# A change to a kernel

A Trainium2 kernel in raw Bass. Each change is traced through the code before it is run; then its result is given, and at the end why.

## The inputs

From the reference program:

~~~python
D_MODEL = 1024
BATCH = 1
SEQ = 256
DEPTH = 2
MIX_WIDTH = D_MODEL
N_MIXERS = 4
GROUP_WIDTH = MIX_WIDTH // N_MIXERS
N_GROUP_HEADS = 4
HEAD_DIM = GROUP_WIDTH // N_GROUP_HEADS
SHORT_CONV_WIDTH = 3
CHUNK = 128
IDX_HEADS = 4
IDX_DIM = 64
TOPK_MAX = 256
CONF_CONV_WIDTH = 31
Q_BLOCK = 128
ROPE_THETA = 10000.0
FFN_HIDDEN = -(-8 * D_MODEL // (3 * 256)) * 256
NORM_EPS = 1e-6
LN_EPS = 1e-5
NEG = -1e30
SPLIT_SIZES = (GROUP_WIDTH, GROUP_WIDTH, GROUP_WIDTH,
               GROUP_WIDTH, GROUP_WIDTH,
               GROUP_WIDTH, GROUP_WIDTH, GROUP_WIDTH,
               IDX_HEADS * IDX_DIM, IDX_DIM, IDX_HEADS,
               GROUP_WIDTH, GROUP_WIDTH)
IN_COLS = sum(SPLIT_SIZES)
DEPTH_2 = 1
GRID_W = 64
CTX_LEN = 256
D_MIX = D_MODEL
D_MLSTM = D_MIX // 2
MLSTM_HEADS = 4
MLSTM_DH = D_MLSTM // MLSTM_HEADS
QKV_BLOCK = 4
N_QKV_BLOCKS = D_MLSTM // QKV_BLOCK
CONV_K = 3
D_FOURIER = D_MIX - D_MLSTM
FOURIER_GROUPS = 4
D_IN_PROJ = 2 * D_MLSTM + D_FOURIER
def setup_inputs(seed=0):
    out = dict(first_inputs(seed))
    for name, value in second_inputs(seed + 1).items():
        if name != "x":
            out[name + "_2"] = value
    return out
def setup_inputs(seed=0):
    import zlib
    import numpy as np
    out = dict(_drawn_inputs(seed))
    spreads = {}
    factors = {'gmlp_ln_b': 3.81,
     'b_conf': 3.083,
     'g_post_ffn_2': 4.79,
     'mlstm_norm_w_2': 2.848,
     'b_router_group_2': 2.685,
     'b_router_expert_2': 5.661}
    for name, (base, spread) in spreads.items():
        noise = np.random.default_rng([zlib.crc32(name.encode()), seed]).standard_normal(out[name].shape)
        drawn = base * np.exp(spread * noise) if base else spread * noise
        out[name] = jnp.asarray(drawn.astype(out[name].dtype))
    for name, factor in factors.items():
        out[name] = (out[name] * factor).astype(out[name].dtype)
    return out
~~~

## The kernel

This version passes the check below. Parts that the changes do not touch are left out, as marked.

~~~python
from contextlib import ExitStack
import numpy as np
import concourse.bass as bass
from concourse import mybir
F32, F32R, I32 = mybir.dt.float32, mybir.dt.float32r, mybir.dt.int32
ALU = mybir.AluOpType
ACT = mybir.ActivationFunctionType
AX = mybir.AxisListType
P = 128
T = 256
NT = T // P
D = 1024
KD = D // P
DEPTH = 2
G = 256
H = 4
HD = G // H
TOPK = 64
SHORT, LONG = 3, 31
FFN = 2816
FB = 256
NFB = FFN // FB
# ... lines 23 to 29 left out
DH = MW // MH
# ... lines 31 to 37 left out
C_GMIX, C_GFFN, C_SHORT = 0, KD, 2 * KD
# ... lines 39 to 41 left out
N_PRM = C_BS + H
C2_PREMIX, C2_PREFFN, C2_CONV = 0, KD, 2 * KD
C2_CONVB = C2_CONV + 3 * MH
C2_NORM, C2_SKIP, C2_C = C2_CONVB + MH, C2_CONVB + 2 * MH, C2_CONVB + 3 * MH
C2_IG, C2_FG = C2_C + 2 * KD, C2_C + 2 * KD + 1
# ... lines 47 to 55 left out
K_ONES = K_BEFORE + P
N_CONST = K_ONES + P
IN_COLS = {"vqi": 512, "kwi": 68, "dadg": 512, "qk": 512, "guv": 512, "abac": 512, "ah": 256}
# ... lines 59 to 64 stand in the diff
class Banks:
    def __init__(self):
        self.count, self.at = [0] * 8, {}
    def add(self, bank, *names, times=1):
        for name in names:
            self.at[name] = (bank, self.count[bank])
            self.count[bank] += times
def layer_banks():
    b = Banks()
    for bank, name in [
# ... lines 75 to 80 left out
    ]:
        b.add(bank, name)
    b.add(4, "gu0", times=NFB)
    b.add(5, "gu1", times=NFB)
# ... lines 85 to 145 left out
class Results:
    def __init__(self, filled, drained, plan, base):
        self.filled, self.drained, self.plan, self.base = filled, drained, plan, base
    def index(self, name, i):
        bank, n = self.plan.at[name]
        return bank, self.base[bank] + n + i
    def room(self, eng, name, i=0):
        bank, n = self.index(name, i)
        eng.wait_ge(self.drained[bank], n + 1)
    def done(self, ins, name):
        ins.then_inc(self.filled[self.plan.at[name][0]], 1)
    def ready(self, eng, name, i=0):
        bank, n = self.index(name, i)
        eng.wait_ge(self.filled[bank], n + 1)
    def moved(self, ins, name):
        ins.then_inc(self.drained[self.plan.at[name][0]], 1)
    def arrived(self, eng, name, i=0):
        bank, n = self.index(name, i)
        eng.wait_ge(self.drained[bank], n + 2)
HIDDEN_T, CHOSEN_T6 = (0, 1, 3, 4), {1: 2, 3: 5}
PIECES, CHOSEN_T7 = ((0, 1), (2, 3), (5, 6), (7, 8)), {1: 4, 3: 9}
def f32(ap):
    return ap.bitcast(F32)
def settle(eng, passed):
    eng.sem_inc(passed, 1)
class Steps:
    def __init__(self, eng, sem, base):
        self.eng, self.sem, self.base, self.n = eng, sem, base, 0
    def did(self, ins):
        self.n += 1
        ins.then_inc(self.sem, 1)
        return self.n
    def need(self, n):
        self.eng.wait_ge(self.sem, self.base + n)
    def then(self, ins):
        self.need(self.did(ins))
def build(nc, a, out):
    ctx = ExitStack()
    with ctx:
        placed = {}
        def sb(name, shape):
            placed[name] = -(-nc.sbuf_base // 32) * 32
            return ctx.enter_context(nc.sbuf_tensor(name, shape, F32))
        def rounded_place(name, of, at, *shape):
            return nc.alloc_sbuf_tensor_at(name, [P, *shape], F32R, offset=placed[of] + 4 * at)
        def sem(name):
            return ctx.enter_context(nc.semaphore(name))
        bank = [ctx.enter_context(nc.psum_tensor(f"bank{n}", [P, 512], F32)) for n in range(8)]
        blocks_w = sb("blocks_w", [P, 2, BLOCK])
# ... lines 195 to 197 left out
        prm = sb("prm", [P, N_PRM])
        prm2 = sb("prm2", [P, N_PRM2])
        x = sb("x", [P, NT, D])
        hT = sb("hT", [P, KD, T])
        hC = sb("hC", [P, KD, T])
        yT = sb("yT", [P, KD, T])
# ... lines 204 to 208 left out
        scratch = sb("scratch", [P, N_SCRATCH])
        class Region:
            def __init__(self, mem, size, at=0):
                self.mem, self.size, self.at = mem, size, at
            def take(self, *shape):
                n = int(np.prod(shape))
                v = self.mem[:, self.at:self.at + n]
                self.at += n
                assert self.at <= self.size, (self.at, self.size)
                names = "abcd"[:len(shape)]
                if len(shape) == 1:
                    return v
                return v.rearrange(f"p ({' '.join(names)}) -> p {' '.join(names)}",
                                   **{k: s for k, s in zip(names[1:], shape[1:])})
        ident = const[:, K_ID:K_ID + P]
        cos2 = const[:, K_COS:K_COS + 2 * HD].rearrange("p (t d) -> p t d", t=NT)
        sin2 = const[:, K_SIN:K_SIN + 2 * HD].rearrange("p (t d) -> p t d", t=NT)
# ... lines 226 to 235 stand in the diff
        va = lay.take(NT, G)
        ra, rb = lay.take(5, HD), lay.take(5, HD)
        ga, gc = lay.take(8, HD), lay.take(8, HD)
        ri = lay.take(NT, 6, HD)
        riT = lay.take(3, T)
        rqT = lay.take(4, T)
        rel_at = lay.at
        rel = [lay.take(H, P), lay.take(H, T)]
        score = [lay.take(P), lay.take(T)]
        work = [lay.take(P), lay.take(T)]
        sel = [lay.take(P), lay.take(T)]
        mx = lay.take(NT, 8)
        cpad = lay.take(2, LONG - 1 + T)
# ... lines 249 to 255 stand in the diff
        conv_n = conv
        rq = xn[:, :, 0:512].rearrange("p t (h d) -> p t h d", h=8)
        acs, sig = xn[:, :, 512:768], xn[:, :, 768:1024]
        chy = sig
        zz = hC[:, :, :].rearrange("p k t -> p (k t)")
        zq = zz[:, 0:1024].rearrange("p (t c) -> p t c", t=NT)
# ... lines 262 to 269 stand in the diff
        cb_at = again.at
        xmp = again.take(MH, 2, CTX + 2)
        actT = again.take(MH, S2)
# ... lines 273 to 277 left out
        xn2 = again.take(NT, D)
        ft_at = again.at
        fT = again.take(4, T)
        w_rt = again.take(KD, NG + NE)
# ... lines 282 to 285 left out
        logit, expert_l, pick1, pick2 = (again.take(NT, NG + NE) for _ in range(4))
        gd, ge, gsel = (again.take(NT, NG) for _ in range(3))
# ... lines 288 to 315 left out
        pos = yT[:, :, :].rearrange("p k t -> p (k t)").rearrange("p (t d) -> p t d", t=NT)
        szT = hC[:, 0:4, :]
        u_rows = hC[:, 4:8, :].rearrange("p k t -> p (k t)").rearrange("p (t c) -> p t c", t=NT)
        w3 = Region(m[:, 3, :], 4096)
# ... lines 320 to 322 left out
        E = Region(m[:, 2, :], 4096).take(2, 2, 4, T)
        flat = blocks_w[:, :, :].rearrange("p s n -> p (s n)")
        modrow = flat[0:2, 0:NMOD * D]
        gpost = flat[0:2, NMOD * D:(NMOD + 2) * D]
        wide = Region(flat, 2 * BLOCK)
        qkvT = wide.take(3, MH, S2)
        vtok = wide.take(4, MH, DH + 1)
        gi, gf, gx, cum, rr, rmax = (wide.take(S2) for _ in range(6))
        filled = [sem(f"filled{n}") for n in range(8)]
        drained = [sem(f"drained{n}") for n in range(8)]
        dve_step, pool_step, passed = sem("dve_step"), sem("pool_step"), sem("passed")
# ... lines 334 to 340 stand in the diff
        ri_ready, rq_ready, ws_ready = sem("ri_ready"), sem("rq_ready"), sem("ws_ready")
        score_ready, score_masked = sem("score_ready"), sem("score_masked")
        sel_ready, sel_masked = sem("sel_ready"), sem("sel_masked")
        conv_ready, var_ready, norm_rstd = sem("conv_ready"), sem("var_ready"), sem("norm_rstd")
        v_norm, v_ready = sem("v_norm"), sem("v_ready")
# ... lines 346 to 352 stand in the diff
        h_var, h_rstd, hn_ready, y_ready = sem("h_var"), sem("h_rstd"), sem("hn_ready"), sem("y_ready")
        g_diff, g_exp, e_diff, e_exp, comb_ready = (sem("g_diff"), sem("g_exp"), sem("e_diff"), sem("e_exp"),
                                                    sem("comb_ready"))
        piece_in = [sem(f"piece{n}_in") for n in range(4)]
        chosen_ready, choice_ready, table_ready = sem("chosen_ready"), sem("choice_ready"), sem("table_ready")
        hi_ready, lo_ready = sem("hi_ready"), sem("lo_ready")
        xg_moved, xg_rounded, hidden_rounded = sem("xg_moved"), sem("xg_rounded"), sem("hidden_rounded")
        slot_ready, y_rounded, y_zero = sem("slot_ready"), sem("y_rounded"), sem("y_zero")
        out_ready, out_stored = sem("out_ready"), sem("out_stored")
        block = ctx.enter_context(nc.Block())
# ... lines 363 to 365 left out
        B1, B0 = NFB // 2, (NFB + 1) // 2
        @block.sync
        def _(sp):
            for t in range(NT):
                sp.dma_start(x[:, t, :], a["x"][t * P:(t + 1) * P, :]).then_inc(x_in, 16)
            sp.dma_start(const[:, :], a["const"]).then_inc(const_in, 16)
            with sp.Fori(0, DEPTH) as l:
                res = layer_results(l)
# ... lines 374 to 381 stand in the diff
                sp.dma_start(wsT.rearrange("p h n -> p (h n)"), a["w_s"][bass.ds(l, 1)]
                             .rearrange("a p n -> p (a n)")).then_inc(prm_in, 16)
# ... lines 384 to 387 left out
                sp.dma_start(m[:, 3, :], w_in("guv")).then_inc(m_in[3], 16)
                src = w_in("abac")
# ... lines 390 to 416 stand in the diff
            sp.wait_ge(block_used[1], B1 * DEPTH + 1)
            sp.dma_start(gpost, a["g_post"].partition_broadcast(2)).then_inc(rows_in, 16)
            sp.wait_ge(filled[3], DEPTH * LAY.count[3])
            sp.dma_start(modrow, a["b_ada"].partition_broadcast(2)).then_inc(rows_in, 16)
            sp.dma_start(yT[:, :, :].rearrange("p k t -> p (k t)"), a["pos"]).then_inc(pos_in, 16)
# ... lines 422 to 427 left out
            with sp.Fori(1, 3) as i:
                for s in range(4):
                    src = a["w_ada"][bass.ds(i, 1), s].rearrange("a p n -> p (a n)")
# ... lines 431 to 470 left out
        @block.tensor
        def _(pe):
            def chain(out_, pairs, first=True, last=True):
                for n, (lhsT, rhs) in enumerate(pairs):
# ... lines 475 to 480 stand in the diff
                def to(job):
                    return bank[LAY.at[job][0]]
                def transposes(name, ready):
                    for t in range(NT):
                        pe.wait_ge(xn_ready, ready + t)
                        for b in range(2):
                            job = f"{name}_{t}{b}"
# ... lines 488 to 492 left out
                def token_job(name, w, t):
                    job, cols = f"{name}{t}", w.shape[2]
                    res.room(pe, job)
                    res.done(chain(to(job)[:, 0:cols], [(hT[:, k, t * P:(t + 1) * P], w[:, k, :]) for k in range(KD)]), job)
# ... lines 497 to 614 left out
                for job, t, u in (("pT0", 0, 0), ("pT1a", 1, 0), ("pT1b", 1, 1)):
                    pe.wait_ge(exp_ready, 8 * l + 4 * t + 4)
                    res.room(pe, job)
                    for h in range(H):
                        ins = pe.transpose(to(job)[:, h * P:(h + 1) * P], lg[t][:, h, u * P:(u + 1) * P], ident)
                    res.done(ins, job)
                for t in range(NT):
# ... lines 622 to 625 left out
                    for h in range(H):
                        ins = chain(to(job)[:, h * HD:(h + 1) * HD],
# ... lines 628 to 632 left out
                    res.arrived(pe, f"av{t}")
                    ins = mixed_rows("ycT", 1, t)
                res.done(ins, "ycT")
# ... lines 636 to 674 stand in the diff
                    down(0, 0, 2 * r + 2)
                down(0, 1, NFB - 1, last=True)
            def to(job):
                return bank[SEC.at[job][0]]
            pe.wait_ge(silu_c, 1)
            with pe.Fori(0, 3) as i:
                for s in range(4):
                    pe.wait_ge(m_in[s], 16 * DEPTH * (2 if s < 2 else 1) + 16 * i + 16)
                    sec.room(pe, f"ada{s}", i)
                    w = m[:, s, :].rearrange("p (k n) -> p k n", k=KD)
                    sec.done(chain(bank[s][0:2, :], [(cs[:, k, :], w[:, k, :]) for k in range(KD)]), f"ada{s}")
# ... lines 686 to 688 left out
            for n, row in enumerate((0, 1, 3, 4)):
                for k in range(KD):
                    ins = pe.transpose(to("modT")[:, 2 * (KD * n + k):2 * (KD * n + k) + 2],
                                       modrow[:, row * D + k * P:row * D + (k + 1) * P], ident[0:2, 0:2])
            sec.done(ins, "modT")
            pe.wait_ge(gate_rows, 2)
# ... lines 695 to 847 left out
            for t in range(NT):
                sec.room(pe, f"rt{t}")
                sec.done(chain(to(f"rt{t}")[:, 0:NG + NE], [(hT[:, k, t * P:(t + 1) * P], w_rt[:, k, :]) for k in range(KD)]),
                         f"rt{t}")
            pe.wait_ge(chosen_ready, 1)
            sec.room(pe, "rank")
            before, ones = const[:, K_BEFORE:K_BEFORE + P], const[:, K_ONES:K_ONES + P]
# ... lines 855 to 867 stand in the diff
                    pairs = [(xn_p[:, t, k * P:(k + 1) * P], choice[:, side, t, :]) for t in range(NT) for xn_p in (xn_h, xn_l)]
                    for n, (lhsT, rhs) in enumerate(pairs):
                        ins = pe.matmul(bank_[:, kk * T:(kk + 1) * T], lhsT, rhs, start=n == 0, stop=n == 3)
# ... lines 871 to 876 left out
            def scatter(i, first=False, last=False):
                for n in range(4):
                    t, c = n // 2, n % 2
                    if first:
                        sec.room(pe, f"ye{n}")
                    for part in range(2):
                        ins = pe.matmul(bank[n][:, :], choice_t[:, i, t * P:(t + 1) * P],
                                        y2[:, part, c * 512:(c + 1) * 512], start=first and part == 0,
# ... lines 885 to 887 left out
            def expert_pass(q, i, final=False):
                p, side = QUAD * q + i, i // 2
                more = not (final and i >= 2)
                for kind, name in enumerate(("eG", "eU")):
# ... lines 892 to 899 left out
                    wh, wl = (v.rearrange("p (k n) -> p k n", k=KD) for v in (w_h[:, kind, :], w_l[:, o, :]))
# ... lines 901 to 925 left out
                for c, name in enumerate(("eD0", "eD1")):
                    sec.room(pe, name, 2 * p)
                    pairs = []
# ... lines 929 to 958 left out
        def _(act):
            act.wait_ge(x_in, 16 * NT)
            with act.Fori(0, DEPTH) as l:
                res = layer_results(l)
                def to(job):
                    return bank[LAY.at[job][0]]
# ... lines 965 to 1002 left out
                copy("ybT", yT[:, 2:4, :], to("ybT")[:, :].rearrange("p (k t) -> p k t", k=2))
                res.ready(act, "cnT")
                for g in range(2):
                    ins = act.activation(yT[:, 6 + g, :], to("cnT")[:, g * T:(g + 1) * T], ACT.Silu,
                                         scale=prm[:, C_LNG + g:C_LNG + g + 1], bias=prm[:, C_LNB + g:C_LNB + g + 1])
                res.moved(ins, "cnT")
                for t in range(NT):
                    act.wait_ge(lg_ready, 2 * l + t + 1)
                    for h in range(H):
                        act.activation(lg[t][:, h, :], lg[t][:, h, :], ACT.Exp, scale=HD ** -0.5, bias=nms[:, t, h:h + 1],
                                       accum_out=rsum[:, t, h:h + 1]).then_inc(exp_ready, 1)
                for job, dst in (("pT0", pT0), ("pT1a", pT1[:, 0]), ("pT1b", pT1[:, 1])):
                    res.ready(act, job)
# ... lines 1016 to 1027 stand in the diff
                sec.ready(act, job)
                sec.moved(act.activation(dst, src, ACT.Copy), job)
            act.wait_ge(drained[3], DEPTH * LAY.count[3] + 1)
            act.wait_ge(prm2_in, 16)
            act.activation(cs.rearrange("p k r -> p r k"), prm2[:, C2_C:C2_C + 2 * KD].rearrange("p (r k) -> p r k", r=2),
                           ACT.Silu).then_inc(silu_c, 1)
# ... lines 1034 to 1037 left out
            for n, (src, o) in enumerate(((ctx_x, 2), (x, 0))):
# ... lines 1039 to 1052 left out
            act.wait_ge(mod_ready, 1)
# ... lines 1054 to 1086 left out
            for h in range(MH):
                sec.ready(act, f"rb{h}")
                for d in range(2):
                    for c in range(4):
                        lo = P if (d, c) == (0, 3) else 0
                        hi = P if (d, c) == (1, 2) else T
# ... lines 1093 to 1116 left out
            def rounded(q, c):
                act.wait_ge(piece_in[c % 4], 16 * (3 * q + c // 4) + 16)
                for j in range(4):
                    at = slice(j * 1024, (j + 1) * 1024)
                    act.activation(w_h[:, c % 3, at], m[:, c % 4, at], ACT.Copy).then_inc(hi_ready, 1)
# ... lines 1122 to 1134 left out
            def expert_pass(q, i, final=False):
# ... lines 1136 to 1146 left out
                act.activation(aT2[:, 0].rearrange("p j s -> p (j s)"), to("e6")[:, :], ACT.Copy).then_inc(hidden_rounded, 1)
# ... lines 1148 to 1157 left out
                if more and i % 2:
                    for n, name in enumerate(("e6", "e7")):
                        choices(name, (i + 1 + n) % QUAD, p + 1 + n)
            for c in range(4):
                sec.ready(act, f"first{c}")
                gathered(to(f"first{c}"), 0, c, c)
# ... lines 1164 to 1166 left out
            with act.Fori(0, NE // QUAD) as q:
# ... lines 1168 to 1171 left out
                for i in range(QUAD):
                    expert_pass(NE // QUAD, i, final=True)
            result_squares("ye")
        @block.vector
        def _(dve):
            dve.memset(half[:, :], -0.5).then_inc(half_ready, 1)
            dve.memset(cpad[:, :, 0:LONG - 1], 0.0).then_inc(pads_ready, 1)
            dve.wait_ge(pads_ready, 1)
            dve.wait_ge(const_in, 16)
            with dve.Fori(0, DEPTH) as l:
                res = layer_results(l)
                S = Steps(dve, dve_step, l * DVE_STEPS)
                def to(job):
                    return bank[LAY.at[job][0]]
                def col(c):
                    return prm[:, c:c + 1]
                def norm(n):
# ... lines 1189 to 1205 stand in the diff
                    hd = HD // 2
                    S.did(dve.tensor_tensor(ra, z5, cos2[:, t, :].unsqueeze(1).to_broadcast([P, 5, HD]), ALU.mult))
                    S.did(dve.tensor_tensor(rb[:, :, 0:hd], z5[:, :, hd:HD],
                                            sin2[:, t, 0:hd].unsqueeze(1).to_broadcast([P, 5, hd]), ALU.mult))
                    S.then(dve.tensor_tensor(rb[:, :, hd:HD], z5[:, :, 0:hd],
                                             sin2[:, t, hd:HD].unsqueeze(1).to_broadcast([P, 5, hd]), ALU.mult))
                    S.then(dve.tensor_tensor(ri[:, t, 0:5, :], ra, rb, ALU.add))
                    dve.tensor_copy(ri[:, t, 5, :], ri[:, t, 4, :]).then_inc(ri_ready, 1)
                res.ready(dve, "da")
                res.arrived(dve, "dg")
                res.moved(dve.tensor_tensor(cpad[:, :, LONG - 1:], to("da")[:, :].rearrange("p (g t) -> p g t", g=2), sig,
                                            ALU.mult), "da")
                res.arrived(dve, "da")
                tap_done = [0, 0]
                def taps(ws):
                    for w in ws:
                        for g in range(2):
                            c, shifted = col(C_LONG + 2 * w + g), cpad[:, g, w:w + T]
# ... lines 1224 to 1228 left out
                            if (w, g) == (LONG - 1, 1):
# ... lines 1230 to 1261 left out
                for t in range(NT):
                    dve.tensor_scalar(sel[t], work[t], TAKEN, 1.0, ALU.is_equal, ALU.subtract).then_inc(sel_ready, 1)
# ... lines 1264 to 1275 left out
                for t in range(NT):
                    dve.tensor_scalar(zg[:, t, G:2 * G], zg[:, t, G:2 * G], bnag[:, t, 0:1], rstd[:, 2 + t:3 + t],
                                      ALU.subtract, ALU.mult).then_inc(v_norm, 1)
# ... lines 1279 to 1299 left out
                for t in range(NT):
# ... lines 1301 to 1306 left out
                    dve.tensor_tensor(yb, yb, zg[:, t, 0:G], ALU.mult).then_inc(yb_ready, 1)
                for t in range(NT):
                    dve.wait_ge(sel_masked, 2 * l + t + 1)
                    nk = (t + 1) * P
                    for job, h0 in ((f"lg{t}a", 0), (f"lg{t}b", 1)):
                        res.ready(dve, job)
                        res.moved(dve.scalar_tensor_tensor(lg[t][:, h0::2, :], sel[t].unsqueeze(1).to_broadcast([P, 2, nk]),
# ... lines 1314 to 1318 left out
                for t in range(NT):
# ... lines 1320 to 1322 left out
                    res.moved(dve.tensor_tensor(ycat[:, t, 1, :].rearrange("p (h d) -> p h d", h=H),
                                                to(f"av{t}")[:, 0:G].rearrange("p (h d) -> p h d", h=H),
                                                rinv[:, t, :].unsqueeze(2).to_broadcast([P, H, HD]), ALU.mult), f"av{t}")
                def add_to_x(name):
                    for n in range(4):
# ... lines 1328 to 1340 stand in the diff
            def to(job):
                return bank[SEC.at[job][0]]
            def copy(job, dst, src):
                sec.ready(dve, job)
                sec.moved(dve.tensor_copy(dst, src), job)
# ... lines 1346 to 1356 left out
            with dve.Fori(0, 3) as i:
                for s in range(4):
                    sec.ready(dve, f"ada{s}", i)
                    part = modrow[:, bass.ds(2048 * i + 512 * s, 512)]
# ... lines 1361 to 1363 left out
            for q in range(2):
                part = modrow[:, (2 + 3 * q) * D:(3 + 3 * q) * D]
                dve.tensor_tensor(part, part, gpost[:, q * D:(q + 1) * D], ALU.mult).then_inc(gate_rows, 1)
# ... lines 1367 to 1374 left out
            ins.then_inc(mod_ready, 1)
# ... lines 1376 to 1417 left out
            def weigh(h):
                dve.wait_ge(e_masked, 4 * h + 4)
                for d in range(2):
                    for n, job in enumerate((f"qk{h}a", f"qk{h}b")):
                        if d == 0:
                            sec.ready(dve, job)
                        part = E[:, h % 2, d, 2 * n:2 * n + 2, :]
# ... lines 1425 to 1430 left out
            def combine(h):
                for d in range(2):
# ... lines 1433 to 1438 left out
                    for t in range(NT):
                        dst = h_rows[:, t, h * DH:(h + 1) * DH]
# ... lines 1441 to 1458 left out
            for n in range(8):
                t, h = n // MH, n % MH
                part = h_rows[:, t, h * DH:(h + 1) * DH]
                ins = dve.tensor_scalar(part, part, bag[:, n, 0:1], rstd[:, n:n + 1], ALU.subtract, ALU.mult)
            ins.then_inc(hn_ready, 1)
            for h in range(MH):
# ... lines 1465 to 1467 left out
                dve.tensor_tensor(yT[:, h, :], hm[:, h, :], szT[:, h, :], ALU.mult).then_inc(y_ready, 1)
# ... lines 1469 to 1480 left out
            def rest_of_piece(q, c):
                for j in range(4):
                    at = slice(j * 1024, (j + 1) * 1024)
                    dve.wait_ge(hi_ready, 48 * q + 4 * c + j + 1)
                    dve.tensor_tensor(w_l[:, c % 4, at], m[:, c % 4, at], f32(w_h[:, c % 3, at]), ALU.subtract).then_inc(lo_ready, 1)
# ... lines 1486 to 1510 left out
            dve.tensor_tensor(gd, logit[:, :, 0:NG], over(t1, NG), ALU.subtract).then_inc(g_diff, 1)
# ... lines 1512 to 1526 left out
            dve.tensor_tensor(t3, t2, t1, ALU.subtract).then_inc(e_diff, 1)
# ... lines 1528 to 1624 left out
        def _(pool):
            for n in range(8):
                pool.sem_inc(drained[n], 1)
            pool.sem_inc(block_used[1], 1)
            pool.wait_ge(half_ready, 1)
            pool.wait_ge(const_in, 16)
            def root(S, dst, src, n, scale, eps, ready):
# ... lines 1632 to 1637 left out
                pool.tensor_tensor(rstd[:, dst:dst + n], v, half[:, 0:n], ALU.pow).then_inc(ready, 1)
            with pool.Fori(0, DEPTH) as l:
# ... lines 1640 to 1658 left out
                for t in range(NT):
                    pool.wait_ge(score_ready, 2 * l + t + 1)
                    settle(pool, passed)
                    part = score[t][:, t * P:(t + 1) * P]
                    pool.affine_select(out=part, in_=part, pattern=[[-1, P]], compare_op=ALU.is_ge, fill=NEG, base=0,
                                       channel_multiplier=1).then_inc(score_masked, 1)
                for t in range(NT):
                    pool.wait_ge(sel_ready, 2 * l + t + 1)
                    settle(pool, passed)
                    part = sel[t][:, t * P:(t + 1) * P]
# ... lines 1669 to 1672 left out
                for t in range(NT):
# ... lines 1674 to 1676 left out
                    pool.tensor_tensor(v, v, lnrow[:, 1, :], ALU.add).then_inc(v_ready, 1)
# ... lines 1678 to 1700 left out
            for h in range(MH):
                sec.arrived(pool, f"rb{h}")
                for d in range(2):
                    for c in (2, 3):
                        part = E[:, h % 2, d, c, (c - 2) * P:(c - 1) * P]
# ... lines 1706 to 1717 left out
            pool.tensor_scalar(y2[:, 0, :], half[:, 0:1].to_broadcast([P, D]), 0.0, None, ALU.mult).then_inc(y_zero, 1)
            pool.tensor_scalar(y2[:, 1, :], half[:, 0:1].to_broadcast([P, D]), 0.0, None, ALU.mult).then_inc(y_zero, 1)
# ... lines 1720 to 1756 left out
def layouts(i):
    cuts = np.cumsum([256] * 9 + [64, 4, 256, 256])[:-1]
    ab, ac, ah, gu, gv, q, k, v, qi, ki, wi, da, dg = np.split(i["w_in"], cuts, axis=2)
# ... lines 1760 to 1811 left out
~~~

## The check

Each version is built for the chip and then run in the instruction-level simulator with its race detector on. The run must end, and the outputs must be finite and agree with the reference within bounds. A version can fail by a data race, a semaphore race, a deadlock, NaN or inf, wrong values, a read of memory that it has not written, or a refusal by the build. The simulator fills memory that was never written with NaN and refuses most reads of bytes that still belong to an earlier tile.

## Change 1, to the kernel above

~~~diff
--- before.py
+++ after.py
@@ -59,6 +59,8 @@
 IN_AT = dict(zip(IN_COLS, np.cumsum([0] + [KD * w for w in IN_COLS.values()])[:-1].tolist()))
 N_IN = KD * sum(IN_COLS.values())
 BLOCK = 3 * KD * FB
+GU = 2 * KD * FB
+SUBS, SUB = 6, BLOCK // 6
 EXPERT = 3 * 4096
 DVE_STEPS, POOL_STEPS = 122, 11
 N_SCRATCH = 13400
@@ -226,10 +228,11 @@
         ccos = const[:, K_CC:K_CC + P]
         nsin = const[:, K_SC:K_SC + P]
         dft = const[:, K_DFT:K_RANK].rearrange("p (t c) -> p t c", t=NT)
-        lay = Region(scratch, N_SCRATCH)
+        lay = Region(scratch, 2 * BLOCK)
         xn = lay.take(NT, D)
-        lnrow = lay.take(2, G)
-        wsT = lay.take(H, P)
+        keep = Region(scratch, N_SCRATCH, 2 * BLOCK)
+        lnrow = keep.take(2, G)
+        wsT = keep.take(H, P)
         zi_at = lay.at
         zi = lay.take(NT, 320)
         wi = lay.take(NT, H)
@@ -249,7 +252,7 @@
         conv = lay.take(2, T)
         ycat = lay.take(NT, 2, G)
         nmx, nms, rsum, rinv = (lay.take(NT, H) for _ in range(4))
-        bnst, bnag = lay.take(4, 6), lay.take(4, 2)
+        bnst, bnag = keep.take(4, 6), keep.take(4, 2)
         again = Region(scratch, N_SCRATCH, rel_at)
         lg = [again.take(H, P), again.take(H, T)]
         chp = Region(scratch, N_SCRATCH, zi_at).take(2, SHORT - 1 + T)
@@ -262,8 +265,12 @@
         zg = zz[:, 1024:2048].rearrange("p (t c) -> p t c", t=NT)
         pT0 = zz[:, 0:512].rearrange("p (h q) -> p h q", h=H)
         pT1 = zz[:, 1024:2048].rearrange("p (s h q) -> p s h q", s=2, h=H)
-        ffn = Region(scratch, N_SCRATCH)
-        sga, aT = ffn.take(2, T), ffn.take(2, T)
+        fw_h = rounded_place("fw_h", "scratch", 0, 2, BLOCK)
+        fw_l = rounded_place("fw_l", "blocks_w", 0, 2, BLOCK)
+        h_h, h_l = rounded_place("h_h", "hT", 0, KD, T), rounded_place("h_l", "hC", 0, KD, T)
+        h_full = hC
+        sga = Region(yT[:, :, :].rearrange("p k t -> p (k t)"), D).take(2, T)
+        a2 = rounded_place("a2", "yT", 2 * T, 2, 2, T)
         again = Region(scratch, N_SCRATCH)
         gb = again.take(2, D)
         modc = again.take(4, KD, 2)
@@ -334,7 +341,8 @@
         const_in, x_in, prm2_in = sem("const_in"), sem("x_in"), sem("prm2_in")
         prm_in, kwi_in, ab_in = sem("prm_in"), sem("kwi_in"), sem("ab_in")
         m_in = [sem(f"m{n}_in") for n in range(4)]
-        block_in = [sem(f"block{n}_in") for n in range(2)]
+        gu_in, down_in = ([sem(f"{w}{n}_in") for n in range(2)] for w in ("gu", "down"))
+        ffn_hi, ffn_lo, h_rounded, h_ready = sem("ffn_hi"), sem("ffn_lo"), sem("h_rounded"), sem("h_ready")
         block_used = [sem(f"block{n}_used") for n in range(2)]
         half_ready, pads_ready = sem("half_ready"), sem("pads_ready")
         ss_ready, rstd_ready, xn_ready = sem("ss_ready"), sem("rstd_ready"), sem("xn_ready")
@@ -346,7 +354,7 @@
         yb_ready, lg_ready, exp_ready, silu_ready = sem("yb_ready"), sem("lg_ready"), sem("exp_ready"), sem("silu_ready")
         rows_in, pos_in, ctx_in, heads_in, router_in = (sem("rows_in"), sem("pos_in"), sem("ctx_in"), sem("heads_in"),
                                                      sem("router_in"))
-        silu_c, mod_ready, mod_rows, gate_rows = sem("silu_c"), sem("mod_ready"), sem("mod_rows"), sem("gate_rows")
+        a_step, silu_c, mod_ready, mod_rows, gate_rows = sem("a_step"), sem("silu_c"), sem("mod_ready"), sem("mod_rows"), sem("gate_rows")
         x_ready, zeros_ready, pre_ready, act_ready = sem("x_ready"), sem("zeros_ready"), sem("pre_ready"), sem("act_ready")
         f_abs, f_log, scan_ready, e_masked, s_ready = (sem("f_abs"), sem("f_log"), sem("scan_ready"), sem("e_masked"),
                                                        sem("s_ready"))
@@ -374,8 +382,8 @@
                 def w_in(name):
                     return a["w_in"][bass.ds(l, 1), :, IN_AT[name]:IN_AT[name] + KD * IN_COLS[name]]\
                         .rearrange("a p n -> p (a n)")
-                def ffn_block(b):
-                    return a["ffn"][bass.ds(l, 1), bass.ds(b, 1)].rearrange("a b p n -> p (a b n)")
+                def ffn_part(b, lo, hi):
+                    return a["ffn"][bass.ds(l, 1), bass.ds(b, 1), :, lo:hi].rearrange("a b p n -> p (a b n)")
                 sp.dma_start(prm[:, :], a["prm"][bass.ds(l, 1)].rearrange("a p n -> p (a n)")).then_inc(prm_in, 16)
                 sp.dma_start(lnrow.rearrange("p r n -> p (r n)"), a["gmlp_ln"][bass.ds(l, 1)]
                              .rearrange("a n -> (a n)").partition_broadcast(P)).then_inc(prm_in, 16)
@@ -390,27 +398,30 @@
                 sp.wait_ge(drained[3], l * LAY.count[3] + 1)
                 sp.dma_start(blocks_w[:, 0, 0:4096], src).then_inc(ab_in, 16)
                 sp.dma_start(blocks_w[:, 0, 4096:6144], w_in("ah")).then_inc(ab_in, 16)
-                src = ffn_block(1)
+                src = ffn_part(1, 0, GU)
                 sp.wait_ge(block_used[1], B1 * l + 1)
-                sp.dma_start(blocks_w[:, 1, :], src).then_inc(block_in[1], 16)
+                sp.dma_start(blocks_w[:, 1, 0:GU], src).then_inc(gu_in[1], 16)
+                sp.dma_start(blocks_w[:, 1, GU:], ffn_part(1, GU, BLOCK)).then_inc(down_in[1], 16)
                 for s, job in ((0, "vqi1"), (1, "qk1")):
                     src = a["w_out"][bass.ds(l, 1), :, s * 4096:(s + 1) * 4096].rearrange("a p n -> p (a n)")
                     res.ready(sp, job)
                     sp.dma_start(m[:, s, :], src).then_inc(m_in[s], 16)
-                src = ffn_block(0)
+                src = ffn_part(0, 0, GU)
                 res.ready(sp, "ah")
                 settle(sp, passed)
-                sp.dma_start(blocks_w[:, 0, :], src).then_inc(block_in[0], 16)
+                sp.dma_start(blocks_w[:, 0, 0:GU], src).then_inc(gu_in[0], 16)
+                sp.dma_start(blocks_w[:, 0, GU:], ffn_part(0, GU, BLOCK)).then_inc(down_in[0], 16)
+                def next_block(b, slot, used):
+                    src = ffn_part(b, 0, GU)
+                    res.ready(sp, "gu1", b - 2)
+                    sp.dma_start(blocks_w[:, slot, 0:GU], src).then_inc(gu_in[slot], 16)
+                    src = ffn_part(b, GU, BLOCK)
+                    sp.wait_ge(block_used[slot], used)
+                    sp.dma_start(blocks_w[:, slot, GU:], src).then_inc(down_in[slot], 16)
                 with sp.Fori(0, B1 - 1) as r:
-                    src = ffn_block(2 * r + 2)
-                    sp.wait_ge(block_used[0], B1 * l + r + 1)
-                    sp.dma_start(blocks_w[:, 0, :], src).then_inc(block_in[0], 16)
-                    src = ffn_block(2 * r + 3)
-                    sp.wait_ge(block_used[1], B1 * l + r + 2)
-                    sp.dma_start(blocks_w[:, 1, :], src).then_inc(block_in[1], 16)
-                src = ffn_block(NFB - 1)
-                sp.wait_ge(block_used[0], B1 * l + B1)
-                sp.dma_start(blocks_w[:, 0, :], src).then_inc(block_in[0], 16)
+                    next_block(2 * r + 2, 0, B1 * l + r + 1)
+                    next_block(2 * r + 3, 1, B1 * l + r + 2)
+                next_block(NFB - 1, 0, B1 * l + B1)
             sp.dma_start(prm2[:, :], a["prm2"]).then_inc(prm2_in, 16)
             for s in range(4):
                 sp.dma_start(m[:, s, :], a["w_ada"][0, s]).then_inc(m_in[s], 16)
@@ -475,6 +486,13 @@
                     ins = pe.matmul(out_, lhsT, rhs, start=first and n == 0, stop=last and n == len(pairs) - 1,
                                     skip_group_check=not (first and last))
                 return ins
+            def split_chain(out_, pairs, first=True, last=True):
+                n = len(pairs)
+                for i, ((xh, xl), (wh, wl)) in enumerate(pairs):
+                    pe.matmul(out_, xh, wh, start=first and i == 0, stop=False, skip_group_check=True)
+                    pe.matmul(out_, xh, wl, start=False, stop=False, skip_group_check=True)
+                    ins = pe.matmul(out_, xl, wh, start=False, stop=last and i == n - 1, skip_group_check=True)
+                return ins
             pe.wait_ge(const_in, 16)
             with pe.Fori(0, DEPTH) as l:
                 res = layer_results(l)
@@ -636,39 +654,43 @@
                 res.arrived(pe, "ycT")
                 out_proj((4, 5), False, True)
                 transposes("tx2", 4 * l + 3)
-                for t in range(NT):
-                    for b in range(2):
-                        res.arrived(pe, f"tx2_{t}{b}")
+                pe.wait_ge(h_ready, 4 * l + 4)
+                def split_by(b, subs):
+                    pe.wait_ge(ffn_lo, SUBS * (NFB * l + b) + subs)
                 def gate_up(slot, j, i):
                     job = f"gu{j}"
                     res.room(pe, job, i)
-                    w = blocks_w[:, slot, 0:4096].rearrange("p (q k n) -> p q k n", q=2, k=KD)
+                    wh, wl = (w[:, 0:GU].rearrange("p (q k n) -> p q k n", q=2, k=KD)[:, :, :, j * P:(j + 1) * P]
+                              for w in (fw_h[:, 1 - slot, :], fw_l[:, slot, :]))
                     for q in range(2):
-                        ins = chain(to(job)[:, q * T:(q + 1) * T],
-                                    [(w[:, q, k, j * P:(j + 1) * P], hT[:, k, :]) for k in range(KD)])
+                        ins = split_chain(to(job)[:, q * T:(q + 1) * T],
+                                          [((wh[:, q, k, :], wl[:, q, k, :]), (h_h[:, k, :], h_l[:, k, :])) for k in range(KD)])
                     res.done(ins, job)
                 def down(slot, j, i, first=False, last=False):
+                    if j == 0:
+                        split_by(i, SUBS)
                     res.arrived(pe, f"gu{j}", i)
                     for n in range(4):
                         t, c = n // 2, n % 2
                         if first:
                             res.room(pe, f"y{n}")
-                        o = 4096 + j * D + c * 512
-                        ins = chain(bank[n][:, :], [(aT[:, j, t * P:(t + 1) * P], blocks_w[:, slot, o:o + 512])], first, last)
+                        o = GU + j * D + c * 512
+                        ins = split_chain(bank[n][:, :], [((a2[:, 0, j, t * P:(t + 1) * P], a2[:, 1, j, t * P:(t + 1) * P]),
+                                                           (fw_h[:, 1 - slot, o:o + 512], fw_l[:, slot, o:o + 512]))], first, last)
                         if last:
                             res.done(ins, f"y{n}")
                     return ins
-                pe.wait_ge(block_in[0], 16 * B0 * l + 16)
+                split_by(0, 4)
                 gate_up(0, 0, 0)
                 gate_up(0, 1, 0)
                 down(0, 0, 0, first=True)
                 with pe.Fori(0, B1) as r:
-                    pe.wait_ge(block_in[1], 16 * B1 * l + 16 * r + 16)
+                    split_by(2 * r + 1, 4)
                     gate_up(1, 0, 2 * r + 1)
                     down(0, 1, 2 * r).then_inc(block_used[0], 1)
                     gate_up(1, 1, 2 * r + 1)
                     down(1, 0, 2 * r + 1)
-                    pe.wait_ge(block_in[0], 16 * B0 * l + 16 * r + 32)
+                    split_by(2 * r + 2, 4)
                     gate_up(0, 0, 2 * r + 2)
                     down(1, 1, 2 * r + 1).then_inc(block_used[1], 1)
                     gate_up(0, 1, 2 * r + 2)
@@ -855,13 +877,6 @@
             chain(to("rank")[:, 0:NE], [(before, chosen[:, 0, :])])
             chain(to("rank")[:, NE:2 * NE], [(ones, chosen[:, 0, :]), (before, chosen[:, 1, :])])
             sec.done(chain(to("rank")[:, 2 * NE:3 * NE], [(ones, chosen[:, t, :]) for t in range(NT)]), "rank")
-            def split_chain(out_, pairs):
-                n = len(pairs)
-                for i, ((xh, xl), (wh, wl)) in enumerate(pairs):
-                    pe.matmul(out_, xh, wh, start=i == 0, stop=False, skip_group_check=True)
-                    pe.matmul(out_, xh, wl, start=False, stop=False, skip_group_check=True)
-                    ins = pe.matmul(out_, xl, wh, start=False, stop=i == n - 1, skip_group_check=True)
-                return ins
             def gather(bank_, side, c):
                 for kk in range(2):
                     k = 2 * c + kk
@@ -1016,12 +1031,34 @@
                     copy(job, dst, to(job)[:, :].rearrange("p (h q) -> p h q", h=H))
                 res.ready(act, "ycT")
                 copy("ycT", yT[:, 4:6, :], to("ycT")[:, :].rearrange("p (k t) -> p k t", k=2))
+                def rounded(slot, r, subs):
+                    if 0 in subs:
+                        act.wait_ge(gu_in[slot], 16 * ((B0, B1)[slot] * l + r + 1))
+                    else:
+                        act.wait_ge(down_in[slot], 16 * ((B0, B1)[slot] * l + r + 1))
+                    for n in subs:
+                        at = slice(n * SUB, (n + 1) * SUB)
+                        act.activation(fw_h[:, 1 - slot, at], blocks_w[:, slot, at], ACT.Copy).then_inc(ffn_hi, 1)
+                rounded(0, 0, range(0, 4))
+                rounded(0, 0, range(4, 6))
                 res.arrived(act, "wo3")
                 squares()
-                with act.Fori(0, NFB) as i:
-                    for j in range(2):
-                        res.ready(act, f"gu{j}", i)
-                        act.activation(sga[:, j, :], to(f"gu{j}")[:, 0:T], ACT.Silu).then_inc(silu_ready, 1)
+                for n in range(4):
+                    t, b = n // 2, n % 2
+                    res.arrived(act, f"tx2_{t}{b}")
+                    part = (slice(None), slice(4 * b, 4 * b + 4), slice(t * P, (t + 1) * P))
+                    act.activation(h_h[part], h_full[part], ACT.Copy).then_inc(h_rounded, 1)
+                def ffn_silu(j, i):
+                    res.ready(act, f"gu{j}", i)
+                    act.activation(sga[:, j, :], to(f"gu{j}")[:, 0:T], ACT.Silu).then_inc(silu_ready, 1)
+                with act.Fori(0, B1) as r:
+                    for s in range(2):
+                        ffn_silu(0, 2 * r + s)
+                        rounded(1 - s, r + s, range(0, 4))
+                        ffn_silu(1, 2 * r + s)
+                        rounded(1 - s, r + s, range(4, 6))
+                for j in range(2):
+                    ffn_silu(j, NFB - 1)
             def to(job):
                 return bank[SEC.at[job][0]]
             def copy(job, dst, src):
@@ -1189,17 +1226,17 @@
                     dve.wait_ge(rstd_ready, 2 * l + n + 1)
                     for t in range(NT):
                         dve.tensor_scalar(xn[:, t, :], x[:, t, :], rstd[:, t:t + 1], None, ALU.mult).then_inc(xn_ready, 1)
-                def gained(name, gain):
-                    for t in range(NT):
-                        for b in range(2):
-                            job = f"{name}_{t}{b}"
-                            res.ready(dve, job)
-                            g = prm[:, gain + 4 * b:gain + 4 * b + 4].unsqueeze(2).to_broadcast([P, 4, P])
-                            res.moved(dve.tensor_tensor(hT[:, 4 * b:4 * b + 4, t * P:(t + 1) * P],
-                                                        to(job)[:, :].rearrange("p (k q) -> p k q", k=4), g, ALU.mult), job)
+                def gained_piece(name, gain, dst, n):
+                    t, b = n // 2, n % 2
+                    job = f"{name}_{t}{b}"
+                    res.ready(dve, job)
+                    g = prm[:, gain + 4 * b:gain + 4 * b + 4].unsqueeze(2).to_broadcast([P, 4, P])
+                    res.moved(dve.tensor_tensor(dst[:, 4 * b:4 * b + 4, t * P:(t + 1) * P],
+                                                to(job)[:, :].rearrange("p (k q) -> p k q", k=4), g, ALU.mult), job)
                 norm(0)
                 dve.wait_ge(prm_in, 48 * l + 48)
-                gained("tx1", C_GMIX)
+                for n in range(4):
+                    gained_piece("tx1", C_GMIX, hT, n)
                 for t in range(NT):
                     res.arrived(dve, f"kwi{t}")
                     z5 = zi[:, t, :].rearrange("p (h d) -> p h d", h=5)
@@ -1328,13 +1365,41 @@
                         res.ready(dve, f"{name}{n}")
                         part = x[:, n // 2, (n % 2) * 512:(n % 2 + 1) * 512]
                         res.moved(dve.tensor_tensor(part, part, bank[n][:, :], ALU.add), f"{name}{n}")
+                def rest_of_block(slot, b, subs):
+                    for n in subs:
+                        at = slice(n * SUB, (n + 1) * SUB)
+                        dve.wait_ge(ffn_hi, SUBS * (NFB * l + b) + n + 1)
+                        dve.tensor_tensor(fw_l[:, slot, at], blocks_w[:, slot, at], f32(fw_h[:, 1 - slot, at]), ALU.subtract)\
+                            .then_inc(ffn_lo, 1)
+                rest_of_block(0, 0, range(0, 4))
                 add_to_x("wo")
                 norm(1)
-                gained("tx2", C_GFFN)
-                with dve.Fori(0, NFB) as i:
-                    for j in range(2):
-                        dve.wait_ge(silu_ready, 2 * NFB * l + 2 * i + j + 1)
-                        res.moved(dve.tensor_tensor(aT[:, j, :], sga[:, j, :], to(f"gu{j}")[:, T:2 * T], ALU.mult), f"gu{j}")
+                rest_of_block(0, 0, range(4, 6))
+                def rest_of_h(n):
+                    t, b = n // 2, n % 2
+                    part = (slice(None), slice(4 * b, 4 * b + 4), slice(t * P, (t + 1) * P))
+                    dve.wait_ge(h_rounded, 4 * l + n + 1)
+                    dve.tensor_tensor(h_l[part], h_full[part], f32(h_h[part]), ALU.subtract).then_inc(h_ready, 1)
+                for n in range(4):
+                    gained_piece("tx2", C_GFFN, h_full, n)
+                    if n:
+                        rest_of_h(n - 1)
+                rest_of_h(3)
+                def ffn_hidden(j, i):
+                    dve.wait_ge(silu_ready, 2 * NFB * l + 2 * i + j + 1)
+                    dve.tensor_tensor(sga[:, j, :], sga[:, j, :], to(f"gu{j}")[:, T:2 * T], ALU.mult).then_inc(a_step, 1)
+                    dve.wait_ge(a_step, 4 * (NFB * l + i) + 2 * j + 1)
+                    dve.tensor_copy(a2[:, 0, j, :], sga[:, j, :]).then_inc(a_step, 1)
+                    dve.wait_ge(a_step, 4 * (NFB * l + i) + 2 * j + 2)
+                    res.moved(dve.tensor_tensor(a2[:, 1, j, :], sga[:, j, :], f32(a2[:, 0, j, :]), ALU.subtract), f"gu{j}")
+                with dve.Fori(0, B1) as r:
+                    for s in range(2):
+                        ffn_hidden(0, 2 * r + s)
+                        rest_of_block(1 - s, 2 * r + s + 1, range(0, 4))
+                        ffn_hidden(1, 2 * r + s)
+                        rest_of_block(1 - s, 2 * r + s + 1, range(4, 6))
+                for j in range(2):
+                    ffn_hidden(j, NFB - 1)
                 add_to_x("y")
                 assert S.n == DVE_STEPS, S.n
             S = Steps(dve, dve_step, DEPTH * DVE_STEPS)
~~~

### Trace

1. The hunks, in order.
- Constants: GU = 2*8*256 = 4096, BLOCK = 6144, SUBS = 6, SUB = 1024.
- Scratch: `lay` is capped at 12288 floats. `lnrow`, `wsT`, `bnst` and `bnag` move to `keep`, from 12288.
- Tensors: `fw_h` on scratch 0..12288, `fw_l` on `blocks_w`, `h_h` on hT, `h_l`/`h_full` on hC, `sga` and `a2` on yT.
- Semaphores: `block_in` goes. `gu_in`, `down_in`, `ffn_hi`, `ffn_lo`, `h_rounded`, `h_ready`, `a_step` come.
- SP: each FFN block is loaded as two parts, from block 2 on through `next_block`.
- PE: `split_chain` moves up with first/last; `gate_up` and `down` use three products; waits on `ffn_lo` and `h_ready`.
- ACT: `rounded`, the rounding of h, `ffn_silu` interleaved with rounding.
- DVE: `gained_piece`, `rest_of_block`, `rest_of_h`, `ffn_hidden`.

2. Region sizes. `lay`: xn 2048; zi 640 → 2688; wi 8 → 2696; va 512 → 3208; ra, rb 640 → 3848; ga, gc 1024 → 4872; ri 768 → 5640; riT 768 → 6408; rqT 1024 → 7432 (`rel_at`); rel 1536 → 8968; score 384 → 9352; work 384 → 9736; sel 384 → 10120; mx 16 → 10136; cpad 2*286 = 572 → 10708; conv 512 → 11220; ycat 1024 → 12244; four [2,4] → 12276. This is within 12288. `keep`: 512 + 512 + 24 + 8 = 1056, ending at 13344, within 13400. Both asserts hold, and total SBUF does not grow.

3. SP counts. Slot 0 receives blocks 0,2,...,10, so `gu_in[0]` rises six times a layer; slot 1 receives 1,3,...,9, five times. ACT waits `16 * ((B0, B1)[slot] * l + r + 1)`. For s=0 it calls `rounded(1, r, ...)` for block 2r+1, and for s=1 `rounded(0, r+1, ...)` for block 2r+2. At r=4 the last is the sixth load of slot 0. The waits match. Two loads of one slot are never in flight on one semaphore: load b of the GU part waits for `gu1` of b-2, which itself needed load b-2 complete.

4. Does a load overwrite weights still in use? The GU part of b waits `res.ready(sp, "gu1", b - 2)`. PE issues gate_up j=0 before j=1, and the Trainium skill's TensorE page says matmuls complete in program order, so both reads are done. The down part waits `block_used[slot]`: b=2, r=0 waits 1, incremented after `down(0, 1, 0)`; b=3 waits `B1 * l + 2`, where pool gave 1 and `down(1, 1, 1)` gives the second. The last, b=10, waits 5, met by r=4. Closed.

5. Does ACT overwrite `fw_h` too early? Block b uses the same half as b-2. Subs 0..3 follow `ffn_silu(0, b-1)`; gate_up(.,0,b-1) is issued after gate_up(.,1,b-2), so the GU reads have ended. Subs 4,5 follow `ffn_silu(1, b-1)`, whose gate_up is issued after `down(.,1,b-2)`. For b=1 the half is scratch 0..6144, with xn in it; tx2 has finished before gu0. For block 0 the half is 6144..12288, written after `res.ready(act, "ycT")`, when ycat has been transposed and the `av` work on rinv has ended. Closed.

6. Does DVE's remainder match? `ffn_hi` value `SUBS*(NFB*l+b)+n+1`: b=0,n=0 waits 1; b=10,n=5 waits 66; ACT makes exactly 66 per layer in that order. `fw_l` is written over `blocks_w` at the same elements it reads. `split_by(b, 4)` and, at j=0 of down, `split_by(i, SUBS)` cover GU and the down part.

7. Is there a cycle? For block b+1, ACT's subs 4,5 wait `down_in`, which waits for `block_used` of b-1, incremented before gate_up(.,1,b); ACT has by then passed silu(1,b). Subs 0..3 wait for the GU load, which needs gu1 of b-1 only. PE's down(.,0,b) needs all six subs of b, produced in the step for b-1. DVE needs silu(1,b-1) and ACT alone. No cycle is visible.

8. h and a2. ACT's rounding waits for `tx2` drained, and the four `h_rounded` increments meet `4*l+n+1`. PE waits `h_ready` at 4*l+4. `sga[j]` for i+1 is written after gu j(i+1), whose `room` waits for DVE's last a2 operation of i. `a2[j]` at i+1 follows gate_up(j, i+1), issued after down(j, i): down(0,0,0) precedes gate_up(1,0,1), and down(0,1,0) precedes gate_up(1,1,1). `a_step` waits are 1, 2, then 3, 4: two increments per j and four per i, consistent. DVE's read-after-write is covered by those waits. yT is free after `wo3`.

9. PSUM. In `gate_up`, q=0 closes before q=1 starts in the same bank. The second start clears bits only, and the finished data remains. The y banks 0..3 start once at `first=True`. Closed.

10. What in scratch 0..12288 must survive from layer 0 to layer 1? `lnrow` and `wsT` were moved out. `cpad` was not: it lies at 10136..10708. Its left pads are written by `dve.memset(cpad[:, :, 0:LONG - 1], 0.0)`, placed before `with dve.Fori(0, DEPTH)`. Within the layer, the printed write is `cpad[:, :, LONG - 1:]` only, and the taps read `cpad[:, g, w:w + T]`, for w=0 columns 0..255, thirty of them pad.

11. Does `fw_h` reach the pads? Slot 0 goes to `fw_h[:, 1]`, scratch 6144..12288. cpad begins at offset 3992 there. Pad g=0 is 3992..4021 (subs 3 and 4, SUB = 1024), and pad g=1 is 4278..4307 (sub 4). Both are written by blocks 0,2,...,10 of layer 0. The old FFN used only scratch 0..1024, so the pads used to survive. No line in the diff zeroes them again. Lines 1224 to 1261 are left out, but they are unchanged, and the old code needed no second zeroing.

12. How does it show in layer 1? The bytes are finite FFN weights, so no NaN, and they have been written. DVE waited for `ffn_hi` and PE's y results before reading, so the order is established and no race appears. The long convolution of tokens 0..29 in both channel groups adds taps times weights instead of zero. The result goes through normalisation, Silu and the output projection into x, then through the later attention-like and routed stages. The size depends on the weights, so a loose bound could absorb it.

13. The only fault found is the lost zero padding of `cpad` in the second layer, certain on every schedule from the printed lines. Semaphores, slot reuse and space all close. The forecast is finite wrong values, with doubt left for the bound and for an unseen refill of the pads.

Verdict before the run: it gives wrong values (chance of passing: 14 in 100).

### Result

The version read memory that it had not written, or went out of bounds.

~~~text
RuntimeError: Attempt to read data for sbuf tensor scratch (id: 21) accessed memory that's potentially conflicting with
  - fw_h_49 (line 192, 
~~~

## Trying a fix

Steps 10 and 11 found it: the message's scratch read conflicting with fw_h fits layer 1's taps reading cpad's pads after fw_h wrote them. The cut message names neither reader nor offset. Zeroing each layer repairs it without more SBUF, unlike moving cpad into keep.

~~~diff
--- before.py
+++ after.py
@@ -1213,8 +1213,8 @@
         def _(dve):
             dve.memset(half[:, :], -0.5).then_inc(half_ready, 1)
-            dve.memset(cpad[:, :, 0:LONG - 1], 0.0).then_inc(pads_ready, 1)
-            dve.wait_ge(pads_ready, 1)
             dve.wait_ge(const_in, 16)
             with dve.Fori(0, DEPTH) as l:
+                dve.memset(cpad[:, :, 0:LONG - 1], 0.0).then_inc(pads_ready, 1)
+                dve.wait_ge(pads_ready, l + 1)
                 res = layer_results(l)
                 S = Steps(dve, dve_step, l * DVE_STEPS)
~~~

Each layer now writes the pads through cpad before its taps. In layer 1 the memset follows add_to_x("y"), whose wait for y3 orders it after the last PE read of fw_h; the ffn_hi waits cover ACT's writes. The count is one per layer, matched by l + 1, and DVE_STEPS stays 122. The remaining risk is a left-out use of pads_ready or another scratch read hidden behind this one. Chance of passing: 82 in 100.

The patched version passed the check.

The pass bears out steps 10 and 11: with the pads written anew in each layer, no refused read and no second fault remains in the simulator; the patched version was not run on a chip. The patch cures the fault. It keeps every part of the change, and moves the memset of the pads and its wait into the layer loop.

## Why change 1 failed

The deciding rule comes from the check: bytes that belong to one tensor after its write may, for most reads, not be read through another tensor. `fw_h` is a tensor of its own over the bytes of `scratch`, so the pads have to be written again through `scratch`, as with `cpad`, before layer 1 reads them, or be kept outside the bytes of `fw_h`. Before the change, the FFN's `sga` and `aT` took only scratch 0..1024, which left the pads alone. A chip would be harmed too: the code makes layer 1 convolve FFN weights in place of zeros. The size of that error was not measured.

The trace in hindsight. Steps 10 and 11 reached the cause; step 12 drew the wrong outcome from it. It said "The bytes are finite FFN weights, so no NaN, and they have been written", and so assumed that written bytes may be read under any name. The stated check refuses most reads of bytes that still belong to an earlier tile. `rounded_place` makes `fw_h` a separate tensor through `alloc_sbuf_tensor_at`, while `cpad` is a view of `scratch`. The read is therefore stopped before any value is compared, and step 13 should have forecast a refused read instead of wrong values. The doubt about a loose bound had no bearing.

Step 11 also miscounts: with `SUB` = 1024, columns 3992..4021 lie in sub 3 alone, not "subs 3 and 4"; only the second pad is in sub 4. Both are still overwritten.

To carry over. When a new tensor is placed over a region, list the bytes that are written before the new tensor's writes and read after them; bytes set once before the layer loop and read in every layer are easy to miss. If the new tensor overwrites such bytes and nothing writes them again through the old tensor, this simulator reports, for most reads, a read of another tensor's bytes before any wrong value is compared.
